# A change to a kernel

A Trainium2 kernel in Tile. Each change is traced through the code before it is run; then its result is given, and at the end why.

## The inputs

From the reference program:

~~~python
D_MODEL = 1024
BATCH = 1
SEQ = 512
DEPTH = 2
N_MIXERS = 2
S5_GROUP = 16
S5_GROUPS = D_MODEL // S5_GROUP
S5_STATE = 64
N_HEADS = 16
HEAD_DIM = D_MODEL // N_HEADS
IDX_HEADS = 8
IDX_DIM = 64
TOPK_MAX = 256
Q_BLOCK = 128
ROPE_THETA = 10000.0
D_FF = ((8 * D_MODEL // 3 + 255) // 256) * 256
N_S5 = (DEPTH + 1) // 2
N_DSA = DEPTH // 2
DSA_PROJ = 3 * D_MODEL + IDX_HEADS * IDX_DIM + IDX_DIM + IDX_HEADS
EPS = 1e-6
kernel_name = 'hybrid_s5_dsa_swiglu_trunk'
_drawn_inputs = setup_inputs
def setup_inputs(seed: int = 0) -> dict:
    key = jax.random.key(seed)
    ks = jax.random.split(key, 20)
    f32 = jnp.float32
    nrm = lambda k, shape, s: jax.random.normal(k, shape, f32) * s
    x = jax.random.normal(ks[0], (BATCH, SEQ, D_MODEL), f32)
    n_idx = jnp.arange(S5_STATE, dtype=f32)
    s5_lambda_re = -0.5 + nrm(ks[1], (N_S5, S5_GROUPS, S5_STATE), 0.01)
    s5_lambda_im = math.pi * n_idx[None, None, :] + nrm(ks[2], (N_S5, S5_GROUPS, S5_STATE), 0.01)
    s5_log_dt = jax.random.uniform(ks[3], (N_S5, S5_GROUPS), f32, math.log(1e-3), math.log(1e-1))
    s5_b_re = nrm(ks[4], (N_S5, S5_GROUPS, S5_STATE, S5_GROUP), (2 * S5_GROUP) ** -0.5)
    s5_b_im = nrm(ks[5], (N_S5, S5_GROUPS, S5_STATE, S5_GROUP), (2 * S5_GROUP) ** -0.5)
    s5_c_re = nrm(ks[6], (N_S5, S5_GROUPS, S5_GROUP, S5_STATE), (2 * S5_STATE) ** -0.5)
    s5_c_im = nrm(ks[7], (N_S5, S5_GROUPS, S5_GROUP, S5_STATE), (2 * S5_STATE) ** -0.5)
    s5_d = nrm(ks[8], (N_S5, D_MODEL), 1.0)
    s5_w_glu = nrm(ks[9], (N_S5, D_MODEL, 2 * D_MODEL), D_MODEL ** -0.5)
    dsa_w_in = nrm(ks[10], (N_DSA, D_MODEL, DSA_PROJ), D_MODEL ** -0.5)
    dsa_q_norm = 1.0 + nrm(ks[11], (N_DSA, HEAD_DIM), 0.02)
    dsa_k_norm = 1.0 + nrm(ks[12], (N_DSA, HEAD_DIM), 0.02)
    dsa_w_o = nrm(ks[13], (N_DSA, D_MODEL, D_MODEL), D_MODEL ** -0.5)
    ffn_w_gate_up = nrm(ks[14], (DEPTH, D_MODEL, 2 * D_FF), D_MODEL ** -0.5)
    ffn_w_down = nrm(ks[15], (DEPTH, D_FF, D_MODEL), D_FF ** -0.5)
    norm_mix = 1.0 + nrm(ks[16], (DEPTH, D_MODEL), 0.02)
    norm_ffn = 1.0 + nrm(ks[17], (DEPTH, D_MODEL), 0.02)
    return {'x': x, 's5_lambda_re': s5_lambda_re, 's5_lambda_im': s5_lambda_im, 's5_log_dt': s5_log_dt,
            's5_b_re': s5_b_re, 's5_b_im': s5_b_im, 's5_c_re': s5_c_re, 's5_c_im': s5_c_im,
            's5_d': s5_d, 's5_w_glu': s5_w_glu, 'dsa_w_in': dsa_w_in, 'dsa_q_norm': dsa_q_norm,
            'dsa_k_norm': dsa_k_norm, 'dsa_w_o': dsa_w_o, 'ffn_w_gate_up': ffn_w_gate_up,
            'ffn_w_down': ffn_w_down, 'norm_mix': norm_mix, 'norm_ffn': norm_ffn}
def setup_inputs(seed=0):
    import zlib
    import numpy as np
    out = dict(_drawn_inputs(seed))
    spreads = {}
    factors = {'s5_lambda_re': 8.0, 'dsa_q_norm': 8.0, 'dsa_k_norm': 8.0, 'norm_mix': 2.902}
    for name, (base, spread) in spreads.items():
        noise = np.random.default_rng([zlib.crc32(name.encode()), seed]).standard_normal(out[name].shape)
        drawn = base * np.exp(spread * noise) if base else spread * noise
        out[name] = jnp.asarray(drawn.astype(out[name].dtype))
    for name, factor in factors.items():
        out[name] = (out[name] * factor).astype(out[name].dtype)
    return out
~~~

## The kernel

This version passes the check below. Parts that the changes do not touch are left out, as marked.

~~~python
from contextlib import ExitStack
import numpy as np
import concourse.bass as bass
import concourse.tile as tile
from concourse import mybir
from concourse.masks import make_identity
from concourse._compat import with_exitstack
F32 = mybir.dt.float32
F32R = mybir.dt.float32r
BF16 = mybir.dt.bfloat16
I32 = mybir.dt.int32
AF = mybir.ActivationFunctionType
ALU = mybir.AluOpType
AX = mybir.AxisListType
PSUM = bass.MemoryType.PSUM
P = 128
D = 1024
S = 512
KT = D // P
FF = 2816
FT = FF // P
EPS = 1e-6
TB = S // P
G = 64
H16 = 16
SP = 64
GP = G // 2
T8 = 8
NCH = S // T8
UN = 8
UGP = GP // UN
GLU_BLOCKS = (0, 0, 4, 4, 2, 2, 2, 2)
ROUND = 12582912.0
# ... lines 34 to 36 left out
EXPC = (1.9875691500e-4, 1.3981999507e-3, 8.3334519073e-3, 4.1665795894e-2, 1.6666665459e-1, 5.0000001201e-1)
TWO_PI = 0.6366197723675814
PIO2 = (1.5703125, 4.837512969970703125e-4, 7.549789948768648e-8)
SINC = (-1.9515295891e-4, 8.3321608736e-3, -1.6666654611e-1)
COSC = (2.443315711809948e-5, -1.388731625493765e-3, 4.166664568298827e-2)
NH = 16
HD = 64
IH = 8
TOPK = 128
FILL = -1.0e30
GONE = -3.0e38
NEG = 2.0**100
NA = 15
NB = 4
def rope_consts():
    inv = (10000.0 ** (-np.arange(0, HD, 2) / HD)).astype(np.float32)
    ang = np.arange(S, dtype=np.float32)[:, None] * inv[None, :]
    cos = np.cos(ang).astype(np.float32)
    sin = np.sin(ang).astype(np.float32)
    return np.concatenate([cos, cos, -sin, sin], axis=1)
class Small:
    def __init__(self, eng, pool, shape, tag):
        self.eng, self.pool, self.shape, self.tag, self.n = eng, pool, list(shape), tag, 0
    def new(self, dt=F32):
        self.n += 1
        return self.pool.tile(self.shape, dt, name=f"{self.tag}{self.n}")
    def tt(self, a, b, op, out=None):
        out = self.new() if out is None else out
        self.eng.tensor_tensor(out, a, b, op=op)
        return out
    def mul(self, a, b, out=None):
        return self.tt(a, b, ALU.mult, out)
    def add(self, a, b, out=None):
        return self.tt(a, b, ALU.add, out)
    def sub(self, a, b, out=None):
        return self.tt(a, b, ALU.subtract, out)
    def ts(self, a, s1, s2, op0, op1=None, out=None):
        out = self.new() if out is None else out
        if op1 is None:
            self.eng.tensor_scalar(out, a, s1, None, op0=op0)
        else:
            self.eng.tensor_scalar(out, a, s1, s2, op0=op0, op1=op1)
        return out
    def stt(self, a, s, b, op0, op1, out=None):
        out = self.new() if out is None else out
        self.eng.scalar_tensor_tensor(out, a, s, b, op0=op0, op1=op1)
        return out
    def exp(self, x, out=None):
        x = self.ts(x, -87.0, 88.0, ALU.max, ALU.min)
        n = self.ts(x, LOG2E, ROUND, ALU.mult, ALU.add)
        self.ts(n, -ROUND, None, ALU.add, out=n)
        r = self.stt(n, -LN2_HI, x, ALU.mult, ALU.add, x)
        self.stt(n, -LN2_LO, r, ALU.mult, ALU.add, r)
        ni = self.new(I32)
        self.eng.tensor_scalar(ni, n, 8388608.0, 127.0 * 8388608.0, op0=ALU.mult, op1=ALU.add)
        q = self.ts(r, EXPC[0], None, ALU.mult, out=n)
        for cf in EXPC[1:] + (1.0,):
            self.stt(q, cf, r, ALU.add, ALU.mult, q)
        return self.stt(q, 1.0, ni.bitcast(F32), ALU.add, ALU.mult, out)
    def cos_sin(self, th):
        n = self.ts(th, TWO_PI, ROUND, ALU.mult, ALU.add)
        self.ts(n, -ROUND, None, ALU.add, out=n)
        r = self.stt(n, -PIO2[0], th, ALU.mult, ALU.add)
        self.stt(n, -PIO2[1], r, ALU.mult, ALU.add, r)
        self.stt(n, -PIO2[2], r, ALU.mult, ALU.add, r)
        r2 = self.mul(r, r)
        s = self.ts(r2, SINC[0], SINC[1], ALU.mult, ALU.add)
        k = self.ts(r2, COSC[0], COSC[1], ALU.mult, ALU.add)
        m = self.ts(n, 0.25, ROUND, ALU.mult, ALU.add)
        self.mul(s, r2, s)
        self.mul(k, r2, k)
        self.ts(m, -ROUND, None, ALU.add, out=m)
        self.stt(s, SINC[2], r2, ALU.add, ALU.mult, s)
        self.stt(k, COSC[2], r2, ALU.add, ALU.mult, k)
        q = self.stt(m, -4.0, n, ALU.mult, ALU.add, m)
        self.stt(s, 1.0, r, ALU.add, ALU.mult, s)
        self.stt(k, -0.5, r2, ALU.add, ALU.mult, k)
        aq = self.ts(q, -1.0, None, ALU.mult, out=n)
        self.ts(k, 1.0, None, ALU.add, out=k)
        self.tt(aq, q, ALU.max, aq)
        cq = self.ts(aq, -1.0, 1.0, ALU.mult, ALU.add)
        sq = self.ts(aq, -1.0, 2.0, ALU.mult, ALU.add)
        self.mul(sq, q, sq)
        c = self.mul(k, cq)
        t = self.mul(s, sq)
        s2 = self.mul(s, cq)
        t2 = self.mul(k, sq)
        return self.sub(c, t, c), self.add(s2, t2, s2)
    def cmul(self, ar, ai, br, bi, outr, outi, tmp):
        t1, t2, t3, t4 = tmp
        self.mul(ar, br, t1)
        self.mul(ai, bi, t2)
        self.mul(ar, bi, t3)
        self.mul(ai, br, t4)
        return self.sub(t1, t2, outr), self.add(t3, t4, outi)
class Trunk:
    def __init__(self, tc, ctx):
        self.tc, self.nc = tc, tc.nc
        nc = tc.nc
        self.cp = ctx.enter_context(tc.tile_pool(name="const", bufs=1))
        self.xp = ctx.enter_context(tc.tile_pool(name="xp", bufs=1))
        self.hp = ctx.enter_context(tc.tile_pool(name="hp", bufs=1))
        self.wp = ctx.enter_context(tc.tile_pool(name="wp", bufs=3))
        self.ap = ctx.enter_context(tc.tile_pool(name="ap", bufs=1))
        self.tp = ctx.enter_context(tc.tile_pool(name="tp", bufs=2))
        self.pp = ctx.enter_context(tc.tile_pool(name="pp", bufs=4, space=PSUM))
        self.ident = self.cp.tile([P, P], F32, name="ident")
        make_identity(nc, self.ident)
        self.ones = self.cp.tile([P, P], F32, name="ones")
        nc.vector.memset(self.ones, 1.0)
        self.mean = self.cp.tile([P, 1], F32, name="mean")
        nc.vector.memset(self.mean, 1.0 / D)
        self.mhalf = self.cp.tile([P, 8], F32, name="mhalf")
# ... lines 150 to 152 left out
    def slot(self, tag, shape, name, dt=F32):
        return self.ap.tile(shape, dt, name=name, tag=tag)
    def scratch(self, k, shape, name, dt=F32):
        return self.xp.tile(shape, dt, name=name, tag=f"x{k}")
    def hslot(self, k, shape, name, dt=F32):
        return self.hp.tile(shape, dt, name=name, tag=f"h{k}")
    def tmp(self, tag, name=None):
        bufs = dict(A=2, B=2, ssq=1)[tag]
        return self.tp.tile([P, S], F32, name=name or tag, tag=tag, bufs=bufs)
    def acc(self, which=None):
        if which is None:
            self.turn = 1 - self.turn
            which = self.turn
        return self.pp.tile([P, S], F32, name=f"acc{which}", bufs=2)
    def tr(self):
        return self.pp.tile([P, S], F32, name="tr", bufs=2)
    def lg(self):
        return self.pp.tile([P, S], F32, name="lg", bufs=2)
    def wblock(self, src, nk, cols, lo_engine=None):
        nc = self.nc
        raw_t = self.wp.tile([P, KT * P], F32, name="w_raw", bufs=2)
        hi_t = self.wp.tile([P, KT * P], F32R, name="w_hi", bufs=3)
        lo_t = self.wp.tile([P, KT * P], F32R, name="w_lo", bufs=3)
        raw, hi, lo = (t[:, : nk * cols] for t in (raw_t, hi_t, lo_t))
        v = "p (k c) -> p k c"
        nc.sync.dma_start(out=raw.rearrange(v, k=nk), in_=src)
        nc.scalar.activation(hi, raw, AF.Copy)
        if lo_engine is None:
            nc.vector.tensor_tensor(lo, raw, hi, op=ALU.subtract)
        else:
            lo_engine.tensor_tensor(lo, raw, hi, op=ALU.subtract)
        return hi.rearrange(v, k=nk), lo.rearrange(v, k=nk)
    def mm3(self, out, whi, wlo, xx, start, stop):
        mm = self.nc.tensor.matmul
        mm(out, lhsT=whi, rhs=xx[:, 0], start=start, stop=False)
        mm(out, lhsT=whi, rhs=xx[:, 1], start=False, stop=False)
        mm(out, lhsT=wlo, rhs=xx[:, 0], start=False, stop=stop)
    def norm_split(self, gain):
# ... lines 191 to 193 left out
        for k in range(KT):
            hk = self.hslot(k, [P, 2, S], f"h{k}", F32R)
            nc.scalar.activation(hk[:, 0], self.x[k], AF.Copy, scale=gain[:, k : k + 1])
            nc.vector.scalar_tensor_tensor(
                hk[:, 1], self.x[k], gain[:, k : k + 1], hk[:, 0], op0=ALU.mult, op1=ALU.subtract)
            if k == 0:
                nc.scalar.activation(ssq, self.x[k], AF.Square)
# ... lines 201 to 208 left out
        ms = self.cp.tile([P, TB], F32, name="ms")
        nc.vector.tensor_scalar(ms, pr[:, :TB], EPS, None, op0=ALU.add)
        rt = self.cp.tile([P, TB], F32, name="rt")
        nc.gpsimd.tensor_tensor(rt, ms, self.mhalf[:, :TB], op=ALU.pow)
        return h, rt
    def rinv_bcast(self, rt):
        nc = self.nc
        diag = self.tmp("A", "diag")
        for t in range(TB):
            nc.vector.tensor_scalar(diag[:, t * P : (t + 1) * P], self.ident, rt[:, t : t + 1], None, op0=ALU.mult)
        pb = self.tr()
        nc.tensor.matmul(pb, lhsT=self.ones, rhs=diag, start=True, stop=True)
        rinv = self.tmp("ssq", "rinv")
        nc.vector.tensor_copy(rinv, pb)
        return rinv
    def ffn(self, gain, w_gu, w_dn):
# ... lines 225 to 235 left out
        for f in range(FT):
# ... lines 237 to 249 left out
            if a[f][0] == "a":
                t = self.slot(f"a{f}", [P, 2, S], f"f{f}", F32R)
            else:
                _, i, j = a[f]
                if i not in big:
                    big[i] = self.slot(f"b{i}", [P, 2, 2, S], f"fb{i}", F32R)
                t = big[i][:, j]
            nc.scalar.activation(t[:, 0], u, AF.Copy)
            nc.vector.tensor_tensor(t[:, 1], u, t[:, 0], op=ALU.subtract)
            at.append(t)
        for d in range(KT):
# ... lines 261 to 269 left out
    def s5(self, gain_row, x_ap, lre, lim, ldt, b_re, b_im, c_re, c_im, d_ap, w_glu):
        nc = self.nc
        V, PL, AC, PE = nc.vector, nc.gpsimd, nc.scalar, nc.tensor
# ... lines 273 to 276 left out
        sp = st.enter_context(tc.tile_pool(name="s5s", bufs=1, side="right"))
        U = [self.hslot(i, [P, 16, NCH], f"U{i}") for i in range(4)]
        def Ug(g):
            return U[g // 16][:, g % 16]
        hB = self.hslot(4, [P, 2, GP, H16], "hB")
        hC = self.hslot(5, [P, 2, GP, H16], "hC")
        Br, Bd, Bs = hB[:, 0], hB[:, 1], hC[:, 0]
        pst = [hC[:, 1].rearrange("p g h -> p (g h)").rearrange("p (k g) -> p k g", k=T8),
               self.tmp("ssq", "psti").rearrange("p (k g) -> p k g", k=T8)]
        Cst = self.hslot(6, [P, G, H16], "Cst")
        Csw = sp.tile([P, G, H16], F32, name="Csw")
        Dd = self.hslot(7, [P, D], "Dd")
        pqr = sp.tile([P, 9, 2, GP], F32, name="pqr")
        pqi = sp.tile([P, 9, 2, GP], F32, name="pqi")
        pwr, pwi, qr, qi = pqr[:, :, 0], pqi[:, :, 0], pqr[:, :T8, 1], pqi[:, :T8, 1]
        qs = sp.tile([P, T8, GP], F32, name="qs")
        ephr = sp.tile([P, 6, GP], F32, name="ephr")
        ephi = sp.tile([P, 6, 2, GP], F32, name="ephi")
        r8 = sp.tile([P, GP], F32, name="r8")
        lam = sp.tile([GP, 2, P], F32, name="lam")
        nc.sync.dma_start(out=lam[:, 0], in_=lre.rearrange("(gp g2) p -> gp (g2 p)", g2=2))
        nc.sync.dma_start(out=lam[:, 1], in_=lim.rearrange("(gp g2) p -> gp (g2 p)", g2=2))
        ldt2 = sp.tile([GP, 2], F32, name="ldt2")
        nc.sync.dma_start(out=ldt2, in_=ldt.rearrange("(gp g2) -> gp g2", g2=2))
        bst = []
        for i, a in enumerate((b_re, b_im)):
            t = self.slot(f"b{i}", [GP, P, H16], f"braw{i}")
            nc.sync.dma_start(out=t, in_=a.rearrange("(gp g2) p h -> gp (g2 p) h", g2=2))
            bst.append(t)
        gb = self.slot("a12", [P, GP, 2, H16], "gb")
        nc.sync.dma_start(out=gb.rearrange("p a b c -> p (a b c)"),
                          in_=gain_row.rearrange("(o d) -> o d", o=1).to_broadcast([P, D]))
        xc = []
        xv = x_ap.rearrange("(c j) d -> c j d", j=T8)
        for j in range(T8):
            t = self.slot(f"a{j}", [NCH, D], f"xc{j}")
            nc.sync.dma_start(out=t, in_=xv[:, j])
            xc.append(t)
        craw = self.slot("b2", [P, 8, 3, SP], "craw")
        for i, a in ((0, c_re), (1, c_im), (2, c_re)):
            nc.sync.dma_start(out=craw[:, :, i], in_=a.rearrange("g h p -> (g h) p").rearrange("(q r) p -> r q p", q=8))
        nc.sync.dma_start(out=Dd, in_=d_ap.rearrange("(o d) -> o d", o=1).to_broadcast([P, D]))
        sgn = sp.tile([P, 1], F32, name="sgn")
        V.memset(sgn[:SP], 1.0)
        V.memset(sgn[SP:], -1.0)
        ldb = sp.tile([GP, 2, SP], F32, name="ldb")
        V.tensor_copy(ldb, ldt2.unsqueeze(2).to_broadcast([GP, 2, SP]))
        pp = self.tr()
        PE.transpose(pp[:, 0:GP], lam[:, 0], ident[:GP, :GP])
        PE.transpose(pp[:, GP : 2 * GP], lam[:, 1], ident[:GP, :GP])
        PE.transpose(pp[:, 2 * GP : 3 * GP], ldb.rearrange("p a b -> p (a b)"), ident[:GP, :GP])
        prm = sp.tile([P, 3, GP], F32, name="prm")
        V.tensor_copy(prm.rearrange("p a b -> p (a b)"), pp[:, : 3 * GP])
        bi = self.scratch(2, [P, GP, H16], "bi")
        for i, t in ((0, Br), (1, bi)):
            pb = self.tr()
            for h in range(H16):
                PE.transpose(pb[:, h * GP : (h + 1) * GP], bst[i][:, :, h], ident[:GP, :GP])
            for g2 in range(2):
                hs = slice(g2 * SP, (g2 + 1) * SP)
                V.tensor_tensor(t[hs], pb[hs].rearrange("p (h g) -> p g h", h=H16), gb[hs, :, g2], op=ALU.mult)
        V.tensor_tensor(Bs, Br, bi, op=ALU.add)
        V.tensor_tensor(Bd, bi, Br, op=ALU.subtract)
        sm = Small(V, sp, [P, GP], "sm")
        cm = [sm.new() for _ in range(4)]
        lr, li = prm[:, 0], prm[:, 1]
        dt = sm.exp(prm[:, 2])
        er = sm.exp(sm.mul(lr, dt))
        co, si = sm.cos_sin(sm.mul(li, dt))
        V.memset(pwr[:, 0], 1.0)
        V.memset(pwi[:, 0], 0.0)
        ar = sm.mul(er, co, pwr[:, 1])
        ai = sm.mul(er, si, pwi[:, 1])
        den = sm.mul(lr, lr, cm[0])
        d2 = sm.mul(li, li, cm[1])
        a1 = sm.ts(ar, -1.0, None, ALU.add)
        rd = sm.add(den, d2, cm[2])
        V.reciprocal(rd, rd)
        fr = sm.mul(a1, lr, qr[:, 0])
        t1 = sm.mul(ai, li, cm[0])
        fi = sm.mul(ai, lr, qi[:, 0])
        t2 = sm.mul(a1, li, cm[1])
        sm.add(fr, t1, fr)
        sm.sub(fi, t2, fi)
        sm.mul(fr, rd, fr)
        sm.mul(fi, rd, fi)
        sm.cmul(fr, fi, ar, ai, qr[:, 1], qi[:, 1], cm)
        sm.cmul(ar, ai, ar, ai, pwr[:, 2], pwi[:, 2], cm)
        sm.cmul(pwr[:, 2], pwi[:, 2], pwr[:, 2], pwi[:, 2], pwr[:, 4], pwi[:, 4], cm)
        for k0 in (2, 4):
            pt_ = [self.scratch(3 + i, [P, 2, k0, 2, GP], f"pt{i}") for i in range(2)]
            sh = [P, k0, 2, GP]
            mr, mi = (t[:, k0].unsqueeze(1).unsqueeze(2).to_broadcast(sh) for t in (pwr, pwi))
            Small(V, sp, sh, "").cmul(pqr[:, 0:k0], pqi[:, 0:k0], mr, mi, pqr[:, k0 : 2 * k0], pqi[:, k0 : 2 * k0],
                                      [pt_[i // 2][:, i % 2] for i in range(4)])
        sm.cmul(pwr[:, 4], pwi[:, 4], pwr[:, 4], pwi[:, 4], pwr[:, 8], pwi[:, 8], cm)
        V.tensor_tensor(qs, qr, qi, op=ALU.add)
        e = er
        for i in range(3):
            e = sm.mul(e, e, r8 if i == 2 else e)
        def twice(c, s_, co_, so):
            sm.mul(s_, s_, cm[0])
            sm.stt(s_, 2.0, c, ALU.mult, ALU.mult, so)
            sm.ts(cm[0], -2.0, 1.0, ALU.mult, ALU.add, co_)
        ca, sa = sm.new(), sm.new()
        twice(co, si, ca, sa)
        twice(ca, sa, co, si)
        twice(co, si, ephr[:, 0], ephi[:, 0, 1])
        for i in range(1, 6):
            twice(ephr[:, i - 1], ephi[:, i - 1, 1], ephr[:, i], ephi[:, i, 1])
        V.tensor_scalar(ephi[:, :, 0], ephi[:, :, 1], -1.0, None, op0=ALU.mult)
        PL.tensor_tensor(Dd, Dd, gb.rearrange("p a b c -> p (a b c)"), op=ALU.mult)
        dv = Dd.rearrange("p (g h) -> p g h", h=H16)
        PL.affine_select(out=dv, in_=dv, compare_op=ALU.is_equal, fill=0.0, base=-(P - H16),
                         pattern=[[0, G], [-1, H16]], channel_multiplier=1)
        ss = sp.tile([NCH, T8], F32, name="ss")
        for j in range(T8):
            junk = self.slot("a14", [NCH, D], "junk")
            AC.activation(junk, xc[j], AF.Square, accum_out=ss[:, j : j + 1])
        V.tensor_scalar(ss, ss, 1.0 / D, EPS, op0=ALU.mult, op1=ALU.add)
        rj = sp.tile([NCH, T8], F32, name="rj")
        PL.tensor_tensor(rj, ss, self.mhalf[:NCH, :T8], op=ALU.pow)
        def tokens(q):
            xn = self.slot(("b0", "b1")[q % 2], [NCH, 8, T8, H16], "xn")
            for j in range(T8):
                i_ = xc[j][:, q * P : (q + 1) * P].rearrange("p (g h) -> p g h", h=H16)
                if j % 4:
                    AC.activation(xn[:, :, j], i_, AF.Copy, scale=rj[:, j : j + 1])
                else:
                    V.tensor_scalar(xn[:, :, j], i_, rj[:, j : j + 1], None, op0=ALU.mult)
            pu = self.tr()
            for g in range(8):
                PE.transpose(pu[:, g * NCH : (g + 1) * NCH], xn[:, g].rearrange("p j h -> p (j h)"), ident[:NCH, :NCH])
            AC.activation(U[q // 2][:, (q % 2) * 8 : (q % 2 + 1) * 8].rearrange("p g c -> p (g c)"), pu, AF.Copy)
        tokens(0)
        for q in range(0, 8, 4):
            for i, t in ((0, Cst), (1, Csw)):
                pc = self.tr()
                for k in range(4):
                    PE.transpose(pc[:, k * P : (k + 1) * P], craw[:, q + k, i : i + 2].rearrange("p a b -> p (a b)"), ident)
                AC.activation(t[:, q * 8 : (q + 4) * 8].rearrange("p g h -> p (g h)"), pc, AF.Copy, scale=sgn)
        for i in range(2):
            for g2 in range(2):
                src = slice(g2 * SP, (g2 + 1) * SP)
                dst = slice(i * SP, (i + 1) * SP)
                AC.activation(pst[0][dst, :, g2::2], pwr[src, 1 : 1 + T8], AF.Copy)
                AC.activation(pst[1][dst, :, g2::2], pwi[src, 1 : 1 + T8], AF.Copy, scale=(-1.0, 1.0)[i])
        NG = UGP * 2 * H16
        MM = []
        CZ = []
        for i in range(2):
            m = self.slot(f"a{10 + i}", [P, T8, NG], f"M{i}")
            PL.memset(m, 0.0)
            MM.append(m)
            cz = sp.tile([P, 2, UGP, 2, H16], F32, name=f"Cz{i}")
            PL.memset(cz, 0.0)
            CZ.append(cz)
        RT = self.scratch(7, [P, 2, UGP, NCH], "RT")
        PL.memset(RT, 0.0)
        y = []
        sh4 = [P, UGP, T8, H16]
        def unit_tables(u):
            gs = slice(u * UGP, (u + 1) * UGP)
            def pw(t):
                return t[:, ::-1, gs].rearrange("p k g -> p g k").unsqueeze(3).to_broadcast(sh4)
            def tb(t):
                return t[:, gs].unsqueeze(2).to_broadcast(sh4)
            W = self.slot(f"a{8 + u % 2}", [P, 2, UGP, T8, H16], "W")
            k1 = self.scratch(0, sh4, "k1")
            k2 = self.scratch(1, sh4, "k2")
            V.tensor_tensor(k1, tb(Br), pw(qs), op=ALU.mult)
            V.tensor_tensor(k2, tb(Bs), pw(qi), op=ALU.mult)
            V.tensor_tensor(W[:, 0], k1, k2, op=ALU.subtract)
            V.tensor_tensor(k2, tb(Bd), pw(qr), op=ALU.mult)
            V.tensor_tensor(W[:, 1], k1, k2, op=ALU.add)
            WT = self.slot("a12", [P, 2, UGP, P], "WT")
            for i in range(2):
                pt = self.tr()
                for j in range(UGP):
                    PE.transpose(pt[:, j * P : (j + 1) * P], W[:, i, j].rearrange("p s h -> p (s h)"), ident)
                AC.activation(WT[:, i].rearrange("p a b -> p (a b)"), pt, AF.Copy)
            cz = CZ[u % 2]
            for i in range(2):
                for g2 in range(2):
                    AC.activation(cz[g2 * SP : (g2 + 1) * SP, i, :, g2],
                                  Cst[i * SP : (i + 1) * SP, u * 8 + g2 : u * 8 + 8 : 2], AF.Copy)
            pk = self.tr()
            for j in range(UGP):
                o = pk[:, j * 2 * H16 : (j + 1) * 2 * H16]
                for i in range(2):
                    PE.matmul(o, lhsT=W[:, i, j].rearrange("p s h -> p (s h)"),
                              rhs=cz[:, i, j].rearrange("p a b -> p (a b)"), start=i == 0, stop=i == 1)
            Kd = sp.tile([P, NG], F32, name="Kd", bufs=2)
            V.tensor_tensor(Kd, pk[:, :NG], Dd[:, u * NG : (u + 1) * NG], op=ALU.add)
            M = MM[u % 2]
            for i in range(T8):
                nc.sync.dma_start(out=M[0 : (i + 1) * H16, i], in_=Kd[(T8 - 1 - i) * H16 : P])
            E = self.tp.tile([P, 2, UGP, NCH], F32, name="E", tag="A")
            ES = self.tp.tile([P, 2, UGP, NCH], F32, name="ES", tag="B")
            PL.memset(E[:, 0, :, 0:1], 1.0)
            PL.memset(E[:, 1, :, 0:1], 0.0)
            for i in range(6):
                n = 1 << i
                sh = [P, 2, UGP, n]
                e1t = sp.tile([P, 2, UGP, NCH // 2], F32, name="e1")
                e2t = sp.tile([P, 2, UGP, NCH // 2], F32, name="e2")
                e1, e2 = e1t[:, :, :, :n], e2t[:, :, :, :n]
                mr = ephr[:, i, gs].unsqueeze(1).unsqueeze(3).to_broadcast(sh)
                mi = ephi[:, i, :, gs].unsqueeze(3).to_broadcast(sh)
                PL.tensor_tensor(e1, E[:, :, :, :n], mr, op=ALU.mult)
                PL.tensor_tensor(e2, E[:, ::-1, :, :n], mi, op=ALU.mult)
                PL.tensor_tensor(E[:, :, :, n : 2 * n], e1, e2, op=ALU.add)
            AC.activation(ES[:, 0], E[:, 1], AF.Copy)
            AC.activation(ES[:, 1], E[:, 1], AF.Copy, scale=-1.0)
            AC.activation(RT[:, u % 2, :, 1:], r8[:, gs].unsqueeze(2).to_broadcast([P, UGP, NCH - 1]), AF.Copy)
            return WT, M, E, ES
        def unit_scan(u, WT, M, E, ES):
            ps = self.lg()
            S4 = ps.rearrange("p (i g c) -> p i g c", i=2, g=UGP)
            for i in range(2):
                for j in range(UGP):
                    for g2 in range(2):
                        hs = slice(g2 * SP, (g2 + 1) * SP)
                        PE.matmul(S4[hs, i, j], lhsT=WT[:, i, j, hs], rhs=Ug((u * UGP + j) * 2 + g2),
                                  start=True, stop=True)
            sh = [P, 2, UGP, NCH]
            z1 = self.scratch(2, sh, "z1")
            z2 = self.scratch(3, sh, "z2")
            z = self.scratch(4, sh, "z")
            Eb = E[:, 0:1].to_broadcast(sh)
            V.tensor_tensor(z1, S4, Eb, op=ALU.mult)
            V.tensor_tensor(z2, S4[:, ::-1], ES, op=ALU.mult)
# ... lines 509 to 513 left out
            X = self.scratch(5 + u % 2, [P, UGP, 2, NCH], "X")
            PL.memset(X[:, :, :, 0:1], 0.0)
            z1 = self.scratch(2, sh, "z1")
            z2 = self.scratch(3, sh, "z2")
            V.tensor_tensor(z1, z, Eb, op=ALU.mult)
            V.tensor_tensor(z2, z[:, ::-1], ES[:, ::-1], op=ALU.mult)
# ... lines 520 to 525 left out
        def unit_out(u, X, M):
            VV = self.slot("a13", [P, 8, T8, H16], "VV")
            Mv = M.rearrange("p i (g h) -> p i g h", h=H16)
            yg = self.slot("a14", [NCH, T8, 8, H16], "yg")
            for b in range(2):
                g0 = u * 8 + b * 4
                v = VV[:, b * 4 : b * 4 + 4]
                def tb(t):
                    return t[:, g0 : g0 + 4].unsqueeze(2).to_broadcast(sh4)
                def pw(t):
                    return t[:, :, g0 : g0 + 4].rearrange("p k g -> p g k").unsqueeze(3).to_broadcast(sh4)
                k2 = self.scratch(1, sh4, "k2")
                V.tensor_tensor(v, tb(Cst), pw(pst[0]), op=ALU.mult)
# ... lines 539 to 541 left out
                for j in range(4):
                    o = py[:NCH, j * P : (j + 1) * P]
                    PE.matmul(o, lhsT=Ug(g0 + j), rhs=Mv[:, :, b * 4 + j], start=True, stop=False)
                    PE.matmul(o, lhsT=X[:, b * 2 + j // 2, j % 2], rhs=v[:, j].rearrange("p i h -> p (i h)"),
                              start=False, stop=True)
                AC.activation(yg[:, :, b * 4 : b * 4 + 4].rearrange("p i g h -> p g i h"),
                              py[:NCH].rearrange("p (g i h) -> p g i h", g=4, i=T8), AF.Gelu_apprx_tanh)
            pt = self.tr()
            for i in range(T8):
                PE.transpose(pt[:, i * NCH : (i + 1) * NCH], yg[:, i].rearrange("p g h -> p (g h)"), ident[:NCH, :NCH])
            yk = self.slot(f"a{u}", [P, 2, S], f"y{u}", F32R)
            pv = pt.rearrange("p (i c) -> p i c", c=NCH)
            hi = yk[:, 0].rearrange("p (c i) -> p i c", i=T8)
            lo = yk[:, 1].rearrange("p (c i) -> p i c", i=T8)
            AC.activation(hi, pv, AF.Copy)
            V.tensor_tensor(lo, pv, hi, op=ALU.subtract)
            y.append(yk)
        part, cut = {}, {}
        def glu_sum(d, i, k0, k1):
            whi, wlo = self.wblock(wg[:, k0:k1, i * D + d * P : i * D + (d + 1) * P], k1 - k0, P)
            pt = self.acc()
            for k in range(k0, k1):
                self.mm3(pt, whi[:, k - k0], wlo[:, k - k0], y[k], k == k0, k == k1 - 1)
            return pt
        def glu_part(d, i, k):
            if d // 2 not in part:
                part[d // 2] = self.slot(f"b{d // 2}", [P, 2, 2, S], "part")
            AC.activation(part[d // 2][:, d % 2, i], glu_sum(d, i, 0, k), AF.Copy)
            cut[d, i] = k
        todo = [(d, i) for d in reversed(range(KT)) for i in range(2)]
        tab = unit_tables(0)
        for u in range(UN):
# ... lines 574 to 576 left out
            X = unit_scan(u, *tab)
# ... lines 578 to 586 left out
        for t in range(TB):
            r = self.slot(f"a{8 + t}", [P, D], f"xr{t}")
            nc.sync.dma_start(out=r, in_=xt[:, t])
            xr.append(r)
        self.x = []
        for k in range(KT):
            xk = self.xp.tile([P, S], F32, name=f"xk{k}", tag=f"x{k}")
            px = self.tr()
            for t in range(TB):
                PE.transpose(px[:, t * P : (t + 1) * P], xr[t][:, k * P : (k + 1) * P], ident)
            AC.activation(xk, px, AF.Copy)
            self.x.append(xk)
        for d in range(KT):
# ... lines 600 to 604 left out
            V.tensor_tensor(sg, ps[0], part[d // 2][:, d % 2, 1], op=ALU.add)
            AC.activation(sg, sg, AF.Sigmoid)
            V.tensor_tensor(vl, ps[1], part[d // 2][:, d % 2, 0], op=ALU.add)
            V.tensor_tensor(vl, vl, sg, op=ALU.mult)
            V.tensor_tensor(self.x[d], self.x[d], vl, op=ALU.add)
        st.close()
    def rope(self, out, src, tab, t, nh, a, b):
        nc = self.nc
        H = HD // 2
        cosb = tab[:, t, 0:HD].unsqueeze(1).to_broadcast([P, nh, HD])
        nc.vector.tensor_tensor(a, src, cosb, op=ALU.mult)
        for lo, hi in ((0, H), (H, 0)):
            nc.vector.tensor_tensor(
                b[:, :, lo : lo + H], src[:, :, hi : hi + H],
                tab[:, t, HD + lo : HD + lo + H].unsqueeze(1).to_broadcast([P, nh, H]), op=ALU.mult)
        nc.vector.tensor_tensor(out, a, b, op=ALU.add)
    def dsa(self, gain, w_in, qg, kg, w_o, rope_ap):
        nc, tc = self.nc, self.tc
        V, PL, AC, PE = nc.vector, nc.gpsimd, nc.scalar, nc.tensor
# ... lines 624 to 626 left out
        sp = st.enter_context(tc.tile_pool(name="dsas", bufs=1, side="right", reuse_waits="tile"))
        h, rt = self.norm_split(gain)
        rtab = self.slot("b3", [P, 3, TB, 2 * HD], "rtab")
        nc.sync.dma_start(out=rtab[:, 0], in_=rope_ap.rearrange("(t p) c -> p t c", p=P))
        H = HD // 2
        for i, g in ((1, qg), (2, kg)):
            gbt = sp.tile([P, HD], F32, name=f"rope_g{i}")
            nc.sync.dma_start(out=gbt, in_=g.rearrange("(o d) -> o d", o=1).to_broadcast([P, HD]))
            for dst, src in ((slice(0, HD), slice(0, HD)), (slice(HD, HD + H), slice(H, HD)),
                             (slice(HD + H, 2 * HD), slice(0, H))):
                n = dst.stop - dst.start
                V.tensor_tensor(rtab[:, i, :, dst], rtab[:, 0, :, dst],
                                gbt[:, src].unsqueeze(1).to_broadcast([P, TB, n]), op=ALU.mult)
        itab, qtab, ktab = rtab[:, 0], rtab[:, 1], rtab[:, 2]
        masks = [sp.tile([P, (b + 1) * P], F32, name=f"mask{b}") for b in range(TB)]
        V.memset(masks[0], 0.0)
        PL.affine_select(out=masks[0], in_=masks[0], compare_op=ALU.is_ge, fill=-NEG, base=0,
                         pattern=[[-1, P]], channel_multiplier=1)
        r2 = sp.tile([P, TB], F32, name="r2")
        V.tensor_tensor(r2, rt, rt, op=ALU.mult)
        wsc = sp.tile([P, TB], F32, name="wsc")
        V.tensor_scalar(wsc, r2, float(IH**-0.5 * HD**-0.5), None, op0=ALU.mult)
        V.tensor_scalar(r2, r2, 1.0 / HD, None, op0=ALU.mult)
        wi = sp.tile([P, TB, IH], F32, name="wi")
        nsq = sp.tile([P, TB, NH], F32, name="nsq")
        vv = [self.slot(t, [P, D], "v" + t) for t in ("a13", "a14")]
        vb = self.slot("b2", [P, 2, D], "vb2")
        vv += [vb[:, 0], vb[:, 1]]
        qi = [[big[:, 2 * e : 2 * e + 2] for e in range(2)]
              for big in (self.slot(f"b{i}", [P, 4, S], f"qi{i}", F32R) for i in range(2))]
        ki = self.slot("a12", [P, 2, S], "ki", F32R)
        def weights(c0, n):
            nk = min(KT, KT * P // n)
            out = []
            for k0 in range(0, KT, nk):
                m = min(nk, KT - k0)
                whi, wlo = self.wblock(win[:, k0 : k0 + m, c0 : c0 + n], m, n, PL)
                out += [(whi[:, j], wlo[:, j]) for j in range(m)]
            return out
        def project(w, t, n):
            pt = self.acc(0)
            ts = slice(t * P, (t + 1) * P)
            for k, (whi, wlo) in enumerate(w):
                for i, (l, ww) in enumerate(((0, whi), (1, whi), (0, wlo))):
                    PE.matmul(pt[:, :n], lhsT=h[k][:, l, ts], rhs=ww, start=(k == 0 and i == 0),
                              stop=(k == KT - 1 and i == 2))
            return pt
        def head_norm(src, nh, t, out, scale):
            sqv = self.tmp("B", "hn_sq")[:, : nh * HD].rearrange("p (h d) -> p h d", d=HD)
            AC.activation(sqv, src, AF.Square)
            ms = sp.tile([P, 4], F32, name="hn_ms", bufs=2)
            V.reduce_sum(ms[:, :nh], sqv, axis=AX.X)
            V.tensor_scalar(ms[:, :nh], ms[:, :nh], r2[:, t : t + 1], EPS, op0=ALU.mult, op1=ALU.add)
            pw = sp.tile([P, 4], F32, name="hn_pw", bufs=2)
            PL.tensor_tensor(pw[:, :nh], ms[:, :nh], self.mhalf[:, :nh], op=ALU.pow)
            V.tensor_scalar(out, pw[:, :nh], rt[:, t : t + 1], scale, op0=ALU.mult, op1=ALU.mult)
        def hv(ap, nh):
            return ap[:, : nh * HD].rearrange("p (h d) -> p h d", d=HD)
        def rope(src, tab, t, nh):
            ab = self.tmp("A", "rope_ab")
            ro = self.tmp("A", "rope_o")
            self.rope(hv(ro, nh), src, tab, t, nh, hv(ab, nh), hv(ab[:, S // 2 :], nh))
            return ro
        def put_T(ro, t):
            pt = self.tr()
            for i in range(2):
                PE.transpose(pt[:, i * P : (i + 1) * P], ro[:, i * P : (i + 1) * P], self.ident)
            v = pt[:, : 2 * P].rearrange("p (i c) -> p i c", i=2)
            return v[:HD], v[HD:]
        def put_q(dst, ro, t):
            ts = slice(t * P, (t + 1) * P)
            for e, v in enumerate(put_T(ro, t)):
                AC.activation(dst[e][:HD, :, ts], v, AF.Copy)
                V.tensor_tensor(dst[e][HD:, :, ts], v, dst[e][:HD, :, ts], op=ALU.subtract)
        def put_k(dst, low, ro, t):
            ts = slice(t * P, (t + 1) * P)
            for e, v in enumerate(put_T(ro, t)):
                AC.activation(dst[e][:HD, :, ts], v, AF.Copy)
                V.tensor_tensor(low[e][:HD, :, ts], v, dst[e][:HD, :, ts], op=ALU.subtract)
                AC.activation(dst[e][HD:, :, ts], v, AF.Copy)
        def index_heads():
            q0 = 3 * D
# ... lines 709 to 714 left out
            for t in range(TB):
                ts = slice(t * P, (t + 1) * P)
                pt = project(w, t, n)
                put_q(qi[1], rope(hv(pt, 4), itab, t, 4), t)
                kp = pt[:, 4 * HD : 5 * HD].rearrange("p (h d) -> p h d", d=HD)
                kf = sp.tile([P, 1], F32, name="kf", bufs=2)
# ... lines 721 to 725 left out
                PE.transpose(pk, kr, self.ident)
                AC.activation(ki[:HD, 0, ts], pk, AF.Copy)
                V.tensor_tensor(ki[:HD, 1, ts], pk, ki[:HD, 0, ts], op=ALU.subtract)
                AC.activation(ki[HD:, 0, ts], pk, AF.Copy)
        def score():
            for b in range(1, TB):
                L = (b + 1) * P
                sc = masks[b]
                for i in range(IH):
# ... lines 735 to 738 left out
                    rl = sp.tile([P, S], F32, name="pe", bufs=3)
                    AC.activation(rl[:, :L], ps[:, :L], AF.Relu)
                    if i == 0:
                        V.tensor_scalar(sc, rl[:, :L], wi[:, b, 0:1], None, op0=ALU.mult)
                    else:
                        V.scalar_tensor_tensor(sc, rl[:, :L], wi[:, b, i : i + 1], sc, op0=ALU.mult, op1=ALU.add)
                    if i == IH - 1:
                        PL.affine_select(out=sc[:, b * P : L], in_=sc[:, b * P : L], compare_op=ALU.is_ge, fill=FILL,
                                         base=0, pattern=[[-1, P]], channel_multiplier=1)
                    yield
        def select():
            for b in range(1, TB):
                sc = masks[b]
                for r in range(TOPK // 8):
                    m8 = sp.tile([P, 8], F32, name="m8", bufs=4)
                    V.max(m8, sc)
                    V.match_replace(out=sc, in_to_replace=m8, in_values=sc, imm_value=GONE)
                    if r == TOPK // 8 - 1:
                        V.tensor_scalar(sc, sc, GONE / 2, -NEG, op0=ALU.is_gt, op1=ALU.mult)
                    yield
        def values(s):
            w = weights(2 * D + s * 4 * HD, 4 * HD)
            for t in range(TB):
                pt = project(w, t, 4 * HD)
                AC.activation(vv[t][:, s * 4 * HD : (s + 1) * 4 * HD], pt[:, : 4 * HD], AF.Copy, scale=rt[:, t : t + 1])
                yield
        qk = {}
        def queries_keys(s):
            q, k, kl = ([self.slot(f"a{s % 2 * 6 + 2 * i + e}", [P, 2, S], f"{nm}{s}{e}", F32R) for e in range(2)]
                        for i, nm in enumerate(("q", "k", "kl")))
            qk[s] = q, k, kl
            w = weights(D + s * 4 * HD, 4 * HD)
            for t in range(TB):
                pk = project(w, t, 4 * HD)
                fk = sp.tile([P, 4], F32, name="fk", bufs=2)
# ... lines 774 to 785 left out
        def make_o(i):
            if i in (0, 2, 5):
                self.ob = self.slot({0: "b0", 2: "b1", 5: "b3"}[i], [P, 2, 2, S], f"o{i}", F32R)
            oo.append(self.slot({4: "a12", 7: "a0"}[i], [P, 2, S], f"o{i}", F32R) if i in (4, 7)
                      else self.ob[:, {0: 0, 1: 1, 2: 0, 3: 1, 5: 0, 6: 1}[i]])
            return oo[-1]
        def attend(s):
            q, k, kl = qk[s]
            po = [self.acc(1) for _ in range(2)]
            rs = sp.tile([P, 2, TB, 2], F32, name="rs", bufs=2)
            for b in range(TB):
                L = (b + 1) * P
                for i in range(4):
# ... lines 799 to 804 left out
                    pe = sp.tile([P, S], F32, name="pe", bufs=3)
                    nm = sp.tile([P, 1], F32, name="nm", bufs=4)
                    V.tensor_tensor_reduce(out=pe[:, :L], in0=pl[:, :L], in1=masks[b], scale=nsq[:, b, hh : hh + 1],
                                           scalar=-GONE, op0=ALU.add, op1=ALU.min, accum_out=nm)
                    sm = sp.tile([P, 1], F32, name="sm", bufs=4)
# ... lines 810 to 814 left out
                    pT = sp.tile([P, S], F32, name="pT", bufs=2)
# ... lines 816 to 831 left out
        def out_proj(half):
            for d in range(KT):
                whi, wlo = self.wblock(wo[:, half * 4 : half * 4 + 4, d * P : (d + 1) * P], 4, P)
                pt = self.acc(0)
                for j in range(4):
                    self.mm3(pt, whi[:, j], wlo[:, j], oo[half * 4 + j], j == 0, j == 3)
                V.tensor_tensor(self.x[d], pt, self.x[d], op=ALU.add)
                yield
        def mix(a, b, na, nb):
            live = True
            while live:
                live = False
                for g, n in ((a, na), (b, nb)):
                    for _ in range(n):
                        live = next(g, self) is not self or live
# ... lines 847 to 854 left out
    def store(self, out):
        nc = self.nc
        ov = out.rearrange("(t p) d -> p t d", p=P)
        for k in range(KT):
            pt = self.tr()
            for t in range(TB):
                nc.tensor.transpose(pt[:, t * P : (t + 1) * P], self.x[k][:, t * P : (t + 1) * P], self.ident)
            o = self.tmp("A", "o")
            nc.scalar.activation(o, pt, AF.Copy)
            nc.sync.dma_start(out=ov[:, :, k * P : (k + 1) * P], in_=o.rearrange("p (t c) -> p t c", c=P))
# ... lines 865 to 868 left out
):
# ... lines 870 to 872 left out
    grow = m.cp.tile([3 * KT, P], F32, name="grow")
    for i, a in enumerate((norm_ffn[0], norm_mix[1], norm_ffn[1])):
        nc.sync.dma_start(out=grow[i * KT : (i + 1) * KT], in_=a.rearrange("(k p) -> k p", p=P))
    gains = m.cp.tile([P, 3 * KT], F32, name="gains")
# ... lines 877 to 883 left out
_INS = [
# ... lines 885 to 888 left out
_OUTS = [((1, 512, 1024), "float32")]
def kernel(**inputs):
# ... lines 891 to 899 left out
    for name, a in named.items():
        arrays[f"in_{name}_dram"] = a
        args.append(nc.dram_tensor(f"in_{name}_dram", a.shape, _mybir.dt.from_np(a.dtype), kind="ExternalInput").ap())
    for i, (shape, dtype) in enumerate(_OUTS):
        dt = _mybir.dt.from_np(_np.dtype(dtype))
        args.append(nc.dram_tensor(f"out_{i}_dram", shape, dt, kind="ExternalOutput").ap())
# ... lines 906 to 910 left out
~~~

## The check

Each version is built for the chip and then run in the instruction-level simulator with its race detector on. The run must end, and the outputs must be finite and agree with the reference within bounds. A version can fail by a data race, a semaphore race, a deadlock, NaN or inf, wrong values, a read of memory that it has not written, or a refusal by the build. The simulator fills memory that was never written with NaN and refuses most reads of bytes that still belong to an earlier tile. Tile gives a tile its slot at its first write; tiles of one tag take their slots in the order in which the code first writes them, while other ready work may be reordered; a deadlock over slots is found when the kernel is built.

## Change 1, to the kernel above

~~~diff
--- before.py
+++ after.py
@@ -93,7 +93,7 @@
         for cf in EXPC[1:] + (1.0,):
             self.stt(q, cf, r, ALU.add, ALU.mult, q)
         return self.stt(q, 1.0, ni.bitcast(F32), ALU.add, ALU.mult, out)
-    def cos_sin(self, th):
+    def cos_sin(self, th, outc, outs):
         n = self.ts(th, TWO_PI, ROUND, ALU.mult, ALU.add)
         self.ts(n, -ROUND, None, ALU.add, out=n)
         r = self.stt(n, -PIO2[0], th, ALU.mult, ALU.add)
@@ -121,7 +121,7 @@
         t = self.mul(s, sq)
         s2 = self.mul(s, cq)
         t2 = self.mul(k, sq)
-        return self.sub(c, t, c), self.add(s2, t2, s2)
+        return self.sub(c, t, outc), self.add(s2, t2, outs)
     def cmul(self, ar, ai, br, bi, outr, outi, tmp):
         t1, t2, t3, t4 = tmp
         self.mul(ar, br, t1)
@@ -290,8 +290,7 @@
         pqi = sp.tile([P, 9, 2, GP], F32, name="pqi")
         pwr, pwi, qr, qi = pqr[:, :, 0], pqi[:, :, 0], pqr[:, :T8, 1], pqi[:, :T8, 1]
         qs = sp.tile([P, T8, GP], F32, name="qs")
-        ephr = sp.tile([P, 6, GP], F32, name="ephr")
-        ephi = sp.tile([P, 6, 2, GP], F32, name="ephi")
+        cs0 = sp.tile([P, 2, GP], F32, name="cs0")
         r8 = sp.tile([P, GP], F32, name="r8")
         lam = sp.tile([GP, 2, P], F32, name="lam")
         nc.sync.dma_start(out=lam[:, 0], in_=lre.rearrange("(gp g2) p -> gp (g2 p)", g2=2))
@@ -303,7 +302,8 @@
             t = self.slot(f"b{i}", [GP, P, H16], f"braw{i}")
             nc.sync.dma_start(out=t, in_=a.rearrange("(gp g2) p h -> gp (g2 p) h", g2=2))
             bst.append(t)
-        gb = self.slot("a12", [P, GP, 2, H16], "gb")
+        nc.sync.dma_start(out=Dd[P - 32 :], in_=d_ap.rearrange("(o d) -> o d", o=1).to_broadcast([32, D]))
+        gb = self.slot("b3", [P, GP, 2, H16], "gb")
         nc.sync.dma_start(out=gb.rearrange("p a b c -> p (a b c)"),
                           in_=gain_row.rearrange("(o d) -> o d", o=1).to_broadcast([P, D]))
         xc = []
@@ -315,10 +315,13 @@
         craw = self.slot("b2", [P, 8, 3, SP], "craw")
         for i, a in ((0, c_re), (1, c_im), (2, c_re)):
             nc.sync.dma_start(out=craw[:, :, i], in_=a.rearrange("g h p -> (g h) p").rearrange("(q r) p -> r q p", q=8))
-        nc.sync.dma_start(out=Dd, in_=d_ap.rearrange("(o d) -> o d", o=1).to_broadcast([P, D]))
         sgn = sp.tile([P, 1], F32, name="sgn")
         V.memset(sgn[:SP], 1.0)
         V.memset(sgn[SP:], -1.0)
+        PL.memset(Dd[: P - 32], 0.0)
+        dv = Dd[P - 32 :].rearrange("p (g h) -> p g h", h=H16)
+        PL.affine_select(out=dv, in_=dv, compare_op=ALU.is_equal, fill=0.0, base=-(32 - H16),
+                         pattern=[[0, G], [-1, H16]], channel_multiplier=1)
         ldb = sp.tile([GP, 2, SP], F32, name="ldb")
         V.tensor_copy(ldb, ldt2.unsqueeze(2).to_broadcast([GP, 2, SP]))
         pp = self.tr()
@@ -341,8 +344,8 @@
         cm = [sm.new() for _ in range(4)]
         lr, li = prm[:, 0], prm[:, 1]
         dt = sm.exp(prm[:, 2])
+        co, si = sm.cos_sin(sm.mul(li, dt), cs0[:, 0], cs0[:, 1])
         er = sm.exp(sm.mul(lr, dt))
-        co, si = sm.cos_sin(sm.mul(li, dt))
         V.memset(pwr[:, 0], 1.0)
         V.memset(pwi[:, 0], 0.0)
         ar = sm.mul(er, co, pwr[:, 1])
@@ -374,21 +377,20 @@
         e = er
         for i in range(3):
             e = sm.mul(e, e, r8 if i == 2 else e)
-        def twice(c, s_, co_, so):
-            sm.mul(s_, s_, cm[0])
-            sm.stt(s_, 2.0, c, ALU.mult, ALU.mult, so)
-            sm.ts(cm[0], -2.0, 1.0, ALU.mult, ALU.add, co_)
-        ca, sa = sm.new(), sm.new()
-        twice(co, si, ca, sa)
-        twice(ca, sa, co, si)
-        twice(co, si, ephr[:, 0], ephi[:, 0, 1])
+        eph = sp.tile([P, 6, 3, GP], F32, name="eph")
+        sq2 = sp.tile([P, 2, GP], F32, name="sq2")
+        cs2 = [sp.tile([P, 2, GP], F32, name=f"cs{i}") for i in range(2)]
+        def twice(src, dst):
+            PL.tensor_tensor(sq2, src, src, op=ALU.mult)
+            PL.tensor_tensor(dst[:, 1], src[:, 0], src[:, 1], op=ALU.mult)
+            PL.tensor_tensor(dst[:, 0], sq2[:, 0], sq2[:, 1], op=ALU.subtract)
+            PL.tensor_tensor(dst[:, 1], dst[:, 1], dst[:, 1], op=ALU.add)
+        twice(cs0, cs2[0])
+        twice(cs2[0], cs2[1])
+        twice(cs2[1], eph[:, 0, :2])
         for i in range(1, 6):
-            twice(ephr[:, i - 1], ephi[:, i - 1, 1], ephr[:, i], ephi[:, i, 1])
-        V.tensor_scalar(ephi[:, :, 0], ephi[:, :, 1], -1.0, None, op0=ALU.mult)
-        PL.tensor_tensor(Dd, Dd, gb.rearrange("p a b c -> p (a b c)"), op=ALU.mult)
-        dv = Dd.rearrange("p (g h) -> p g h", h=H16)
-        PL.affine_select(out=dv, in_=dv, compare_op=ALU.is_equal, fill=0.0, base=-(P - H16),
-                         pattern=[[0, G], [-1, H16]], channel_multiplier=1)
+            twice(eph[:, i - 1, :2], eph[:, i, :2])
+        AC.activation(eph[:, :, 2], eph[:, :, 1], AF.Copy, scale=-1.0)
         ss = sp.tile([NCH, T8], F32, name="ss")
         for j in range(T8):
             junk = self.slot("a14", [NCH, D], "junk")
@@ -467,6 +469,8 @@
                     PE.matmul(o, lhsT=W[:, i, j].rearrange("p s h -> p (s h)"),
                               rhs=cz[:, i, j].rearrange("p a b -> p (a b)"), start=i == 0, stop=i == 1)
             Kd = sp.tile([P, NG], F32, name="Kd", bufs=2)
+            if u == 0:
+                V.tensor_tensor(Dd[P - 32 :], Dd[P - 32 :], gb[P - 32 :].rearrange("p a b c -> p (a b c)"), op=ALU.mult)
             V.tensor_tensor(Kd, pk[:, :NG], Dd[:, u * NG : (u + 1) * NG], op=ALU.add)
             M = MM[u % 2]
             for i in range(T8):
@@ -481,8 +485,8 @@
                 e1t = sp.tile([P, 2, UGP, NCH // 2], F32, name="e1")
                 e2t = sp.tile([P, 2, UGP, NCH // 2], F32, name="e2")
                 e1, e2 = e1t[:, :, :, :n], e2t[:, :, :, :n]
-                mr = ephr[:, i, gs].unsqueeze(1).unsqueeze(3).to_broadcast(sh)
-                mi = ephi[:, i, :, gs].unsqueeze(3).to_broadcast(sh)
+                mr = eph[:, i, 0, gs].unsqueeze(1).unsqueeze(3).to_broadcast(sh)
+                mi = eph[:, i, :0:-1, gs].unsqueeze(3).to_broadcast(sh)
                 PL.tensor_tensor(e1, E[:, :, :, :n], mr, op=ALU.mult)
                 PL.tensor_tensor(e2, E[:, ::-1, :, :n], mi, op=ALU.mult)
                 PL.tensor_tensor(E[:, :, :, n : 2 * n], e1, e2, op=ALU.add)
~~~

### Trace

1. The hunks in order.
 - `cos_sin` takes `outc, outs`, and its last subtract and add write there instead of back into `c` and `s2`.
 - `ephr` and `ephi` leave pool `sp` (bufs=1); `cs0 = sp.tile([P, 2, GP], F32, name="cs0")` enters.
 - `Dd` is loaded only on partitions 96..127; `gb` moves from tag a12 to b3.
 - The old `Dd` load goes. A Pool memset of `Dd[:96]` and an `affine_select` on `Dd[96:]` come before the parameter transposes.
 - The `cos_sin` call moves ahead of `er` and writes `cs0[:, 0]` and `cs0[:, 1]`.
 - `twice` becomes four Pool ops; new `sp` tiles are `eph`, `sq2` and the list `cs2`, named f"cs{i}". The old gain multiply and select of `Dd` go.
 - `unit_tables` multiplies `Dd[96:]` by `gb[96:]` at u == 0.
 - `mr` and `mi` index `eph`.

2. `cos_sin`. The last writes are `self.sub(c, t, outc)` and `self.add(s2, t2, outs)`. Operands c, t, s2 and t2 are all written just above, and both outputs are [P, GP] halves of `cs0`. The returned `co` and `si` are those halves, and `ar` and `ai` read them afterwards. `er` reads only `lr` and `dt`, so the swap of order with `exp` changes no value.

3. `Dd`. Does the diagonal still land where it did? Old: base -(128-16) = -112 over partitions 0..127, so p = 112 + h is kept. New: base -(32-16) = -16 over channels 0..31, so channel 16 + h is kept, which is partition 112 + h when channels are counted from the operand's first partition. Partitions 0..95 are zeroed by the memset and 96..127 come from the DMA, so the whole tile is written before `Kd` reads `Dd[:, u * NG : ...]`. Selecting before multiplying by the gain gives the same result, because a zero times a finite gain stays zero. The vector multiply has both SBUF inputs starting at partition 96, one quadrant, so it avoids the mixed-quadrant hazard that the Trainium skill describes for VectorE.

4. `gb` in b3. Could the late read block a slot? `gb` is now read in `unit_tables(0)` after `WT` has taken a12; in a12 that would have had `WT` waiting for a later reader, but the tag is now b3. The next printed first write under b3 in this phase is `part` (d = 7, d // 2 = 3), made by `glu_part`, which uses finished `y` tiles. `tab = unit_tables(0)` precedes the loop that makes those. The calls in the left-out loop lines are not guessed at. b0, b1 and b2 hold `braw` and `craw`, so there is no clash.

5. `eph` indices. The slice `:0:-1` on a size-3 dimension names 2 then 1, that is (-sin, sin), the order of the old `ephi[:, i, :, gs]`. Plane 2 is written by the ScalarE copy with scale -1.0 from plane 1 for all six i. Reversed slices already occur in `E[:, ::-1, ...]`; this one also carries a stop. `mr` takes plane 0, the cosine.

6. Arithmetic of `twice`. c² - s² and 2cs are the double-angle formulas. Three calls reach 8θ in `eph[:, 0, :2]`, and five more reach 256θ. Rounding grows roughly twofold per doubling, to around 256 × 1e-7, about the size that the old 1 - 2s² form allows. No certain wrong value follows.

7. Space. Out go 768 + 1536 for `ephr` and `ephi`, and 256 for `ca` and `sa`: 2560 B. In come `cs0` 256, `eph` 2304, `sq2` 256 and `cs2` 512 if its tiles have slots of their own: 3328 B. That is a growth of at most 768 B.
 - Fixed pools: ap 15×4096 + 4×8192 = 94208; xp 16384; hp 32768; wp 32768; tp 10240; const about 1760. Sum 188128.
 - `sp` before: `Csw` 4096, `pqr`/`pqi` 4608, `qs` 1024, `ephr`/`ephi` 2304, `r8` 128, `lam` 1024, `ldb`/`prm` 896, 29 `sm` temporaries 3712, small ones about 130, `Cz` 2048, `Kd` 1024, `e1`/`e2` 2048. Sum about 23040.
 - After: about 211940 of about 208 KiB. The printed lines fit, narrowly; allocations in left-out lines are not counted.

8. Names. The count in step 7 gave each `cs2` tile a slot of its own; do the names allow that? `cs2 = [sp.tile([P, 2, GP], F32, name=f"cs{i}") for i in range(2)]` yields the names cs0 and cs1. The name cs0 is already that of the tile made earlier in the same pool. No tag is passed, so what keys the slot? The code itself answers: `acc` calls `self.pp.tile([P, S], F32, name=f"acc{which}", bufs=2)` and `tr` uses name="tr", bufs=2; acc0, acc1, tr and lg with two buffers each make exactly the eight PSUM banks, so repeated calls with one name share slots. `Small.new` numbers its names to keep its temporaries apart. Pool `sp` has bufs=1, so `cs0` and `cs2[0]` share one slot, and step 7's sum drops by 256 B.

9. Is the sharing harmless? Take the first call, `twice(cs0, cs2[0])`, on Pool:
 - op 1: `sq2 = src * src` reads the old `cs0`. No new slot of that tag is needed.
 - op 2: `PL.tensor_tensor(dst[:, 1], src[:, 0], src[:, 1], op=ALU.mult)` is the first write to `cs2[0]`, so here it needs the cs0 slot. The same instruction reads `cs0`, the tile still holding it.
 - The holder's release depends on all of its accessors, op 2 among them. Op 2 cannot be placed until the slot is free, and the slot is not free until op 2 has been placed and is done.
 
 Reordering does not help, since one instruction is on both sides. The other readers (`ar`, `ai`, op 1) finish, yet op 2 remains. The later calls, `twice(cs2[0], cs2[1])` into cs1 and `twice(cs2[1], eph[:, 0, :2])`, have distinct tags but wait on the first.

10. Remaining places. `sq2` is a single tile rewritten by each call, with dependencies tracked; `eph` is written plane by plane under one name. Neither reuses a slot under a live reader.

11. Weighing. The `Dd` split, the move of `gb`, the indices and the doubling formulas hold up. The slim space margin and the slice with a stop are minor doubts. The shared name cs0 with one buffer is certain on every schedule: an instruction waits for a slot whose release waits for that instruction. The forecast is that the build finds a slot deadlock at the first `twice` call, before anything is simulated.

Verdict before the run: it deadlocks (chance of passing: 4 in 100).

### Result

The version deadlocked.

~~~text
DeadlockException: Deadlock detected!
Tile E_873 (needed by I-875, InstMemset from kernel.py::480) is waiting for a slot of tag 'A' of pool 'tp' (bufs=2); all of that tag's slots are held by E_501, E_582.
Tile X_1093 (needed by I-1094, InstMemset from kernel.py::519) is waiting for a slot of tag 'x5' of pool 'xp' (bufs=1); all of that tag's slots are held by X_663.
Tile X_1308 (needed by I-1309, InstMemset from kernel.py::519) is waiting for a slot of tag 'x6' of pool 'xp' (bufs=1); all of that tag's slots are held by X_935.
Tile xr2_2182 (needed by I-2183, InstDMACopy from kernel.py::593) is waiting for a slot of tag 'a10' of pool 'ap' (bufs=1); all of that tag's slots are held by M0_446.
Tile xr3_2184 (needed by I-2185, InstDMACopy from kernel.py::593) is waiting for a slot of tag 'a11' of pool 'ap' (bufs=1); all of that tag's slots are held by M1_450.
Tile cs0_340 (needed by I-343, InstTensorTensor from kernel.py::385) is waiting for a slot of tag 'cs0' (without tag= or offset=, a tile's tag is its name) of pool 's5s' (bufs=1); all of that tag's slots are held by cs0_103.
Tile VV_945 (needed by I-948, InstTensorTensor from kernel.py::542) is waiting for a slot of tag 'a13' of pool 'ap' (bufs=1); all of that tag's slots are held by VV_787.
Tile w_raw_1336 (needed by I-1339, InstDMACopy from kernel.py::178) is waiting for a slot of tag 'w_raw' (without tag= or offset=, a tile's tag is its name) of pool 'wp' (bufs=2); all of that tag's slots are held by w_raw_1146, w_raw_1319.
Tile w_hi_1147 (needed by I-1150, InstActivation from kernel.py::179) is waiting for a slot of tag 'w_hi' (without tag= or offset=, a tile's tag is its name) of pool 'wp' (bufs=3); all of that tag's slots are held by w_hi_1105, w_hi_1119, w_hi_1133.
Tile k2_961 (needed by I-963, InstTensorTensor from kernel.py::543) is waiting for a slot of tag 'x1' of pool 'xp' (bufs=1); all of that tag's slots are held by k2_947.
[cut]
~~~

## Trying a fix

Steps 8 and 9 found this fault: cs0_340, the tile cs2[0], needs the one slot of tag cs0 in pool s5s, held by cs0_103, which the same instruction, I-343 at kernel.py::385, still reads. The repair must give the cs2 tiles names of their own.

~~~diff
--- before.py
+++ after.py
@@ -380,5 +380,5 @@
         eph = sp.tile([P, 6, 3, GP], F32, name="eph")
         sq2 = sp.tile([P, 2, GP], F32, name="sq2")
-        cs2 = [sp.tile([P, 2, GP], F32, name=f"cs{i}") for i in range(2)]
+        cs2 = [sp.tile([P, 2, GP], F32, name=f"csd{i}") for i in range(2)]
         def twice(src, dst):
             PL.tensor_tensor(sq2, src, src, op=ALU.mult)
~~~

With the names csd0 and csd1 the first twice call writes a slot that no earlier tile holds, so its second instruction no longer waits for itself, and the other waits in the message likely follow from that one. The pool grows by 256 B, to the 211940 B of step 7, against about 208 KiB. Left-out allocations could exceed that narrow margin, and the slice with a stop and the doubling's rounding have not yet been run. These risks are moderate. Chance of passing: 77 in 100.

The patched version passed the check.

The run confirms that the new names end the deadlock and that the outputs stay within bounds in the simulator; the patched version was not run on a chip. The patch cures the fault and gives up nothing of the change but the shared 256 B slot. One phrase is false: "The pool grows by 256 B, to the 211940 B of step 7". That figure is about the sum of all pools; pool `s5s` itself holds some 23800 B.

## Why change 1 failed

Without tag= or offset= a tile's tag is its name, as the message states, and pool `s5s` has bufs=1. A slot passes on only after every accessor of its holder, so an instruction that reads the holder cannot also make the first write to the successor. Before the change, `ca` and `sa` came from `sm.new()`, which numbers each name, and no tile named cs0 was among them.

On a chip. The build stops while the instructions are being ordered, so no program exists and nothing reaches a chip.

The trace in hindsight. Steps 8 and 9 decided it. The message confirms the tag rule that step 8 inferred from `acc` and `tr`.

Step 4 could not see the left-out loop lines, and step 7 left out their allocations. The patched version's pass settles, for this check, the doubts on space, the slice with a stop, the doubling error and the `gb` move. They passed together; no run tested one of them alone.

To carry over. When a change adds tiles without a bufs= of their own to a pool with bufs=1, expand every formatted name and compare it with the names already there; where no tag= or offset= is given, a repeated name deadlocks if the new tile's first write also reads the old tile, or if some use of the old tile can only come after that write.
